# A change to a kernel

A Trainium2 kernel in Tile. Each change is traced through the code before it is run; then its result is given, and at the end why.

## The inputs

From the reference program:

~~~python
D_MODEL = 2048
BATCH = 1
SEQ = 256
DEPTH = 1
DEC_BATCH = 1
DEC_SEQ = 512
PAST_LEN = 128
H_A = 8
DK_A = 128
DV_A = 128
W_A = H_A * DV_A
CONV_DIM = 2 * H_A * DK_A + H_A * DV_A
KCONV = 5
CHUNK = 64
H_B = 8
Q_LORA = 1536
KV_LORA = 512
D_NOPE = 128
D_ROPE = 64
DV_B = 128
W_B = H_B * DV_B
Q_BLOCK = 128
ROPE_THETA = 10000.0
EPS = 1e-6
IN_SPLITS = (CONV_DIM, W_A, H_A, H_A, H_A, H_A, Q_LORA, KV_LORA, D_ROPE, W_B, D_MODEL, D_MODEL)
N_IN = sum(IN_SPLITS)
kernel_name = 'hybrid_gdn_mla_gated_encoder'
_drawn_inputs = setup_inputs
def setup_inputs(seed: int = 0) -> dict:
    key = jax.random.key(seed)
    ks = jax.random.split(key, 24)
    nrm = lambda k, shape, fan: jax.random.normal(k, shape, jnp.float32) * (fan ** -0.5)
    gain = lambda k, shape: 1.0 + 0.02 * jax.random.normal(k, shape, jnp.float32)
    def dt_bias(k):
        dt = jnp.exp(jax.random.uniform(k, (DEPTH, H_A), jnp.float32) * (math.log(0.1) - math.log(0.001)) + math.log(0.001))
        return dt + jnp.log(-jnp.expm1(-dt))
    def a_log(k):
        return jnp.log(jax.random.uniform(k, (DEPTH, H_A), jnp.float32, 1.0, 16.0))
    return {
        'x_prompt': jax.random.normal(ks[0], (BATCH, SEQ, D_MODEL), jnp.float32),
        'x_sample': jax.random.normal(ks[1], (DEC_BATCH, DEC_SEQ, D_MODEL), jnp.float32),
        'norm_in': gain(ks[2], (DEPTH, D_MODEL)),
        'w_in': nrm(ks[3], (DEPTH, D_MODEL, N_IN), D_MODEL),
        'conv_w': nrm(ks[4], (DEPTH, KCONV, CONV_DIM), KCONV),
        'a_log_f': a_log(ks[5]),
        'dt_bias_f': dt_bias(ks[6]),
        'a_log_b': a_log(ks[7]),
        'dt_bias_b': dt_bias(ks[8]),
        'o_norm_a': gain(ks[9], (DEPTH, DV_A)),
        'q_a_norm': gain(ks[10], (DEPTH, Q_LORA)),
        'w_q_b': nrm(ks[11], (DEPTH, Q_LORA, H_B * (D_NOPE + D_ROPE)), Q_LORA),
        'kv_a_norm': gain(ks[12], (DEPTH, KV_LORA)),
        'w_kv_b': nrm(ks[13], (DEPTH, KV_LORA, H_B * (D_NOPE + DV_B)), KV_LORA),
        'w_pa': nrm(ks[14], (DEPTH, W_A, D_MODEL), W_A),
        'w_pb': nrm(ks[15], (DEPTH, W_B, D_MODEL), W_B),
        'w_out': nrm(ks[16], (DEPTH, D_MODEL, D_MODEL), D_MODEL),
        'norm_f': gain(ks[17], (D_MODEL,)),
    }
def setup_inputs(seed=0):
    import zlib
    import numpy as np
    out = dict(_drawn_inputs(seed))
    spreads = {}
    factors = {'norm_in': 5.514, 'o_norm_a': 28.193, 'q_a_norm': 8.0, 'kv_a_norm': 8.0, 'norm_f': 7.974}
    for name, (base, spread) in spreads.items():
        noise = np.random.default_rng([zlib.crc32(name.encode()), seed]).standard_normal(out[name].shape)
        drawn = base * np.exp(spread * noise) if base else spread * noise
        out[name] = __import__('jax').numpy.asarray(drawn.astype(out[name].dtype))
    for name, factor in factors.items():
        out[name] = (out[name] * factor).astype(out[name].dtype)
    return out
~~~

## The kernel

This version passes the check below. Parts that the changes do not touch are left out, as marked.

~~~python
from contextlib import ExitStack
import numpy as np
import concourse.bass as bass
import concourse.tile as tile
from concourse import mybir
F32 = mybir.dt.float32
F32R = mybir.dt.float32r
AF = mybir.ActivationFunctionType
ALU = mybir.AluOpType
AX = mybir.AxisListType
PSUM = bass.MemoryType.PSUM
DRAM = bass.MemoryType.DRAM
P = 128
T = 768
NS = 512
D = 2048
KT = D // P
H = 8
NCH = T // P
SEQS = ((0, 1, 2, 3), (4, 5))
EPS = 1e-6
HALVES = ((0, 512), (512, 256))
HT = T // 2
CW = 512
WAIT = 2300.0
STEP = 3000.0
PACE = 46000.0
# ... lines 28 to 41 stand in the diff
        self.tc, self.nc, self.a = tc, tc.nc, a
        self.es = ExitStack()
        self.lo_turn = 0
        self.clock = 0.0
        self.tasks = []
        self.count = 0
        self.last_pe = None
        self.heads_on = False
        self.nosync = mybir.DependencyInfo(mybir.DependencyClass.NoSync, mybir.DependencyReason.DATA)
    def pin(self, ins, cost):
        if self.last_pe is not None:
# ... lines 53 to 58 stand in the diff
        self.pin(ins, 2.5 + (max(n, 2 * m) if rhs.dtype == F32R else 4 * max(n, m)) / 2.4)
    def tr(self, out, in_, identity):
        self.pin(self.nc.tensor.transpose(out, in_, identity), 110)
    def spawn(self, gen, wait=0.0):
        self.count += 1
        self.tasks.append((self.clock + wait, self.count, gen))
    def step_tasks(self, force=False):
# ... lines 66 to 73 left out
        try:
            w = next(t[2])
            self.tasks.append((self.clock + w, t[1], t[2]))
# ... lines 77 to 79 left out
    def run(self, main):
        for want in main:
            while self.step_tasks():
# ... lines 83 to 86 left out
    def pool(self, name, bufs=1, space=None, es=None, side=None):
        kw = {k: v for k, v in (("space", space), ("side", side)) if v is not None}
        if space is None:
            kw["reuse_waits"] = "tile"
        return (es or self.es).enter_context(self.tc.tile_pool(name=name, bufs=bufs, **kw))
    def apsum(self):
        return self.aux.tile([P, 512], F32, name="aps", tag="a")
    def evt(self):
        return self.ev.tile([P, T], F32, name="evt", tag="ev", bufs=3)
    def setup(self):
# ... lines 97 to 101 left out
        self.gin, self.gq, self.gkv, self.ona = cols[:, 0:16], cols[:, 16:28], cols[:, 28:32], cols[:, 32:33]
        self.convw = cols[:, 33:153].rearrange("p (t k) -> p t k", k=5)
        self.nf = cols[:, 153:169]
        self.ngin = c.tile([P, KT], F32, name="ngin")
# ... lines 106 to 112 left out
        self.lat_d = self.dram.tile([16, P, T], F32, name="lat_d")
# ... lines 114 to 134 left out
    def weights7(self, src):
        nc = self.nc
        raw = self.wp.tile([P, CW], F32, name="wraw", tag="wraw", bufs=3)
        nc.sync.dma_start(raw, src)
        raw = raw.rearrange("p (b c) -> p b c", b=4)
        out = []
        hi, lo = (self.wp.tile([P, CW], F32R, name=n, tag=n, bufs=3).rearrange("p (b c) -> p b c", b=4) for n in ("whi", "wlo"))
        nc.scalar.copy(hi[:, 1:], raw[:, 1:])
        nc.vector.tensor_tensor(lo[:, 1:], raw[:, 1:], hi[:, 1:].bitcast(F32), op=ALU.subtract)
        thi, tlo = (self.wq.tile([P, 4, P], F32R, name=n, bufs=2) for n in ("Thi", "Tlo"))
        t = self.scratch()
        tt = lambda o, x, y: nc.vector.tensor_tensor(o, x, y, op=ALU.subtract)
        tt(t[:, 1], raw[:, 0], raw[:, 1])
        tt(t[:, 2], raw[:, 3], raw[:, 0])
        tt(t[:, 0], raw[:, 3], t[:, 1])
        tt(t[:, 3], raw[:, 2], t[:, 0])
        nc.scalar.copy(thi, t)
        nc.gpsimd.tensor_tensor(tlo, t, thi.bitcast(F32), op=ALU.subtract)
        return (hi, lo), (thi, tlo)
    def seven(self, done, ahead):
        nc = self.nc
        n = len(self.sx)
        ps = [self.seven_ps.tile([P, 512], F32, name=f"P{i}")[:, :HT] for i in range(7)]
        for j in range(n):
            ahead()
            w = self.w7.pop(0)
            for p, (g, b, x) in zip(ps, self.SEVEN):
                hi, lo = w[g]
                xh, xl = self.sx[j][x]
                for i, (wt, xt) in enumerate(((hi, xh), (lo, xh), (hi, xl))):
                    self.mm(p, wt[:, b], xt, start=(j == 0 and i == 0), stop=(j == n - 1 and i == 2))
                    yield
            if j in self.after:
                self.after[j]()
        f = [self.feature() for _ in range(2)]
        f11, f21, f12, f22 = f[0][:, :HT], f[0][:, HT:T], f[1][:, :HT], f[1][:, HT:T]
        add = lambda eng, out, a, b: eng.tensor_tensor(out, a, b, op=ALU.add)
        s15 = self.pair()
        s1, s5 = s15[:, 0], s15[:, 1]
        nc.scalar.copy(s1, ps[0])
        add(nc.vector, f11, ps[1], s1)
        add(nc.vector, f12, ps[2], s1)
        add(nc.vector, f22, ps[3], f12)
        nc.scalar.copy(s5, ps[4])
        add(nc.vector, f21, ps[5], f22)
        add(nc.vector, f12, ps[6], f12)
        add(nc.gpsimd, f22, f22, s5)
        add(nc.gpsimd, f12, f12, s5)
        def finish():
            yield 4000
            for i in range(2):
# ... lines 186 to 191 stand in the diff
        for j in range(n):
            xa, xb = (sp.tile([P, T], F32, name=s, bufs=2) for s in ("xa", "xb"))
# ... lines 194 to 224 stand in the diff
        nc.vector.reciprocal(r, r)
        yield 24000
        for c0, m in ((0, 4), (4, 2)):
            bp = self.aux1.tile([P, 512], F32, name="bp")
            for n in range(c0, c0 + m):
                self.mm(bp[:, (n - c0) * P:(n - c0 + 1) * P], r[:, n:n + 1].broadcast_to([P, P]), self.ident, start=True, stop=True)
# ... lines 231 to 234 left out
        cv = self.pool("cv", es=self.ses)
        self.pad = cv.tile([P, 776], F32, name="pad")
        nc.gpsimd.memset(self.pad, 0.0)
    def phase0(self, pairs):
        nc, a = self.nc, self.a
        n = KT // 2
        self.wp = self.pool("wp")
        self.xa = self.pool("xa", es=self.xes, side="right")
        es = ExitStack()
        sp = self.pool("sx", es=es, side="right")
        two = lambda pool, sh, name: tuple(pool.tile(sh, F32R, name=name + x) for x in "hl")
        A = [two(self.xa, [P, HT], f"A{j}") for j in range(n)]
        B = [two(self.xa, [P, 2, HT], f"B{j}") for j in range(n)]
        S = {j: two(self.xa if j < 2 else sp, [P, 4, HT], f"S{j}") for j in list(range(2)) + list(reversed(range(2, n)))}
        self.sxt = [(A[j], B[j], S[j]) for j in range(n)]
        self.sx = []
        for j in range(n):
            d = {"A11": A[j], "A12": tuple(t[:, 0] for t in B[j]), "A22": tuple(t[:, 1] for t in B[j])}
            d.update({s: tuple(t[:, i] for t in S[j]) for i, s in enumerate(("S1", "S2", "S4", "S3"))})
            self.sx.append(d)
        self.wq = self.pool("wq", es=es)
        self.scratch = lambda: self.wq.tile([P, 4, P], F32, name="T", bufs=2)
        self.seven_ps = self.pool("p7", 1, PSUM, es)
        self.aux1 = self.pool("aux1", 1, PSUM, es)
        self.w7 = []
        steps = iter([(i, j) for i, _ in pairs for j in range(n)])
# ... lines 261 to 270 stand in the diff
                prepare()
        def ahead():
            prepare()
            if next(combos, 1) is not None:
                self.startup_done()
        def opened():
            self.startup_done = lambda: None
            ses.close()
# ... lines 279 to 282 left out
            self.sq = self.pool("sq", es=es)
            self.pair = lambda: self.sq.tile([P, 2, HT], F32, name="s15")
            self.feature = lambda: self.sq.tile([P, 776], F32, name="f", bufs=3)
            self.acc = self.sq.tile([P, T], F32, name="acc")
            self.vcol, self.qcol = (self.const.tile([P, NCH], F32, name=n) for n in ("vcol", "qcol"))
            self.one = self.const.tile([P, 1], F32, name="one")
            nc.gpsimd.memset(self.one, 1.0)
# ... lines 290 to 295 stand in the diff
        for i, done in pairs:
# ... lines 297 to 303 stand in the diff
        self.work_pools()
        self.setup2()
        self.xs = []
        for k in range(KT):
            j = k % n
            t1, t2 = (A[j], self.C[j]) if k < n else tuple(tuple(t[:, i] for t in B[j]) for i in range(2))
            self.xs.append([(0, HT) + t1, (512, HT) + t2])
    def rest_of_x(self, k0, S):
        for k in (k0, k0 + 1):
            raw = self.pad[:, 388 * (k % 2):388 * (k % 2) + HT]
            self.nc.sync.dma_start(raw, self.a["xT"][k][:, HT:])
            hi, lo = (t[:, k % 4] for t in S[k // 4])
            self.halves(hi, lo, raw, self.gin[:, k:k + 1])
            self.C.append((hi, lo))
    def first_weights(self):
        m = 4 * 96
        self.w0 = [self.weights(self.a["w0"][:, c * m:(c + 1) * m], m) for c in range(2)]
    def weights(self, src, n=CW, eng=None):
        nc = self.nc
        raw = self.wp.tile([P, CW], F32, name="wraw", tag="wraw", bufs=3)
        nc.sync.dma_start(raw[:, :n], src)
        hi = self.wp.tile([P, CW], F32R, name="whi", tag="whi", bufs=3)
        lo = self.wp.tile([P, CW], F32R, name="wlo", tag="wlo", bufs=3)
        nc.scalar.copy(hi[:, :n], raw[:, :n])
        if eng is None:
            eng = nc.gpsimd if self.lo_turn % 3 or self.heads_on else nc.vector
# ... lines 330 to 332 left out
    def project(self, src, nkt, xs, m=P, chunks=None):
        ps = self.main.tile([P, 1024], F32, name="ps", tag="ps")
        per = CW // P
        for c0 in range(0, nkt, per):
            hi, lo = chunks[c0 // per] if chunks and c0 // per < len(chunks) else self.weights(src[:, c0 * m:(c0 + per) * m], per * m)
# ... lines 338 to 348 left out
    def halves(self, dst_h, dst_l, src, g=None, eng=None):
        nc = self.nc
        if g is None:
            nc.scalar.copy(dst_h, src)
            (eng or nc.vector).tensor_tensor(dst_l, src, dst_h.bitcast(F32), op=ALU.subtract)
        else:
            nc.scalar.activation(dst_h, src, AF.Copy, scale=g)
            nc.vector.scalar_tensor_tensor(dst_l, src, g, dst_h.bitcast(F32), op0=ALU.mult, op1=ALU.subtract)
    def three(self, ps, lhs, rhs, ls, rs, start, stop):
        for i, (l, r) in enumerate(((0, 0), (0, 1), (1, 0))):
            self.mm(ps, lhs[l][ls], rhs[r][rs], start=(start and i == 0), stop=(stop and i == 2))
    def parts(self, t):
        return [(o, n, t[0][:, o:o + n], t[1][:, o:o + n]) for o, n in HALVES]
    def rows(self, col, out):
# ... lines 363 to 376 left out
    def gates(self, ps):
# ... lines 378 to 401 left out
        nc.vector.tensor_tensor(u, u, d, op=ALU.subtract)
        nc.vector.scalar_tensor_tensor(av, av, 0.0, u, op0=ALU.max, op1=ALU.add)
# ... lines 404 to 407 left out
        nc.vector.tensor_tensor(self.glo, gcol, self.ghi.bitcast(F32), op=ALU.subtract)
# ... lines 409 to 411 left out
        for i, m in enumerate((self.mUI, self.mLI, self.SL, self.SU, self.ones, self.ones)):
            o = (i % 2) * 8
            self.mm(cv[:, i], m, gcol[:, :, o:o + 8], start=True, stop=True)
# ... lines 415 to 417 left out
    def conv(self, ct, f):
        nc, pad, w = self.nc, self.pad, self.convw
        for t, n in ((0, NS), (NS, T - NS)):
            c = t + 2 + 4 * (t >= NS)
            nc.vector.tensor_tensor(pad[:, c:c + n], f[:, t:t + n], self.rstd[:, t:t + n], op=ALU.mult)
        yield 2000
# ... lines 424 to 430 stand in the diff
        nc.sync.dma_start(self.qkv_d[ct][:, NS:T], f[:, NS + 4:T + 4])
    def gdn_setup(self):
        nc, gp = self.nc, self.gp
        self.X = [gp.tile([P, NCH, P], F32, name=f"X{d}") for d in range(2)]
# ... lines 435 to 438 left out
    def gdn(self):
        nc, gp, heads, last = self.nc, self.gp, self.heads, -PACE
        for h in range(H):
            heads.append(dict(h=h, prev=heads[-1] if h else None, merged=0, left=4))
        self.spawn(self.gdn_ahead())
        for h, s in enumerate(heads):
            while h > 1 and not heads[h - 2].get("chained"):
                yield 500
            kq = s["kq"] = gp.tile([P, 2, T], F32, name="kq", bufs=2)
            for i, t in enumerate((8 + h, h)):
                nc.sync.dma_start(kq[:, i, :], self.qkv_d[t])
            yield 4000
            while not s.get("decayed") or self.clock < last + PACE or (h and not heads[h - 1].get("placed")):
                yield 500
            last = self.clock
            yield from self.gdn_front(s)
# ... lines 455 to 462 left out
    def gdn_inverse(self, s):
        gp = self.gp
        R = yield from self.gdn_blocks(s)
# ... lines 466 to 482 left out
    def gdn_decays(self, s):
        nc, gp, h = self.nc, self.gp, s["h"]
        E = s["E"] = gp.tile([P, 2, NCH, P], F32, name="E", bufs=3)
        for d in range(2):
            mask = self.minc[d].unsqueeze(1).broadcast_to([P, 3, P])
            for g0 in (0, 3):
                parts = []
# ... lines 490 to 508 left out
        for c0, n, ps in self.tposed(kT):
# ... lines 510 to 540 left out
        for c0, n, ps in self.tposed(s["kq"][:, 1, :]):
# ... lines 542 to 553 left out
        for c0, n, ps in self.tposed(vT):
            nc.vector.tensor_tensor(vs[:, c0:c0 + n, :], ps, sk[:, 0, c0:c0 + n].unsqueeze(2).broadcast_to([P, n, P]), op=ALU.mult)
        s["valued"] = True
    def gdn_blocks(self, s):
        nc, gp = self.nc, self.gp
        U, X, W, V = s["U"], self.X, self.W, self.V
# ... lines 560 to 563 left out
        rows = [slice(32 * b, 32 * b + 32) for b in range(4)]
# ... lines 565 to 583 left out
    def gdn_place(self, s, R):
        nc, X, W = self.nc, self.X, self.W
        cols = [R[:, :, 0:24].rearrange("p a (g d n) -> p d n a g", g=2, d=2)[:, d] for d in range(2)]
        for b in range(4):
            r = slice(32 * b, 32 * b + 32)
            o = 32 * (b % 2)
            dst = [X[1][r, :, r]] + [W[0][r, :, o:o + 32]] * (b < 3)
            for d, t in zip((1, 0), dst):
                nc.scalar.copy(t.rearrange("p n (a g) -> p n a g", g=2), cols[d][r])
            dst = [X[0][r, :, r]] + [W[1][r, :, o:o + 32]] * (b > 0)
            for d, t in zip((0, 1), dst):
                nc.vector.transpose(t, cols[d][r])
    def gdn_merge(self, s, d):
        nc, gp, U, X, W = self.nc, self.gp, s["U"][:, d], self.X[d], self.W[d]
        src = lambda p: slice(64 * p + 32 * d, 64 * p + 32 * d + 32)
        dst = lambda p: slice(64 * p + 32 * (1 - d), 64 * p + 32 * (1 - d) + 32)
        wc = slice(32 * d, 32 * d + 32)
        q1 = self.apsum()
        qs = s["q1s"]
        for p in range(2):
            A, B = src(p), dst(p)
            for n in range(NCH):
                self.mm(q1[B, 32 * n:32 * n + 32], U[A, n, B], W[A, n, wc], start=True, stop=True, tile_position=(A.start, B.start))
        for p in range(2):
            B = dst(p)
# ... lines 609 to 611 left out
        for p in range(2):
            A, B = src(p), dst(p)
# ... lines 614 to 617 left out
        for p in range(2):
            A, B = src(p), dst(p)
# ... lines 620 to 623 left out
        A, B = slice(64 * d, 64 * d + 64), slice(64 * (1 - d), 64 * (1 - d) + 64)
# ... lines 625 to 639 left out
    def gdn_chain(self, s, q, d):
        nc, gp, h, o = self.nc, self.gp, s["h"], s["E"][:, d]
        chunks = SEQS[q] if d == 0 else SEQS[q][::-1]
        S = None
        for step, n in enumerate(chunks):
            first, last = step == 0, step == len(chunks) - 1
# ... lines 646 to 669 left out
            if not last:
# ... lines 671 to 675 left out
                S = new
# ... lines 677 to 685 left out
    def gdn_end(self, s):
# ... lines 687 to 693 left out
        for n in range(NCH):
            nc.scalar.activation(junk, o[0][:, n, :], AF.Square, scale=rq[:, n:n + 1], accum_out=so[:, n:n + 1])
        nc.scalar.activation(so, so, AF.Sqrt, bias=self.eps, scale=1.0 / P)
        f = gp.tile([P, NCH], F32, name="f", bufs=2)
# ... lines 698 to 703 left out
        oa = self.evt()
        for c0, n, ps in self.tposed(o[0].rearrange("p n c -> p (n c)")):
            w = slice(c0 * P, (c0 + n) * P)
            nc.vector.scalar_tensor_tensor(oa[:, w], ps.rearrange("p n c -> p (n c)"), self.ona, sga[:, w], op0=ALU.mult, op1=ALU.mult)
        nc.sync.dma_start(self.oa_d[s["h"]], oa)
    def done(self, t):
        nc = self.nc
        first, dst, func = next(x for x in ((72, self.smb_d, AF.Sigmoid), (56, self.sma_d, AF.Sigmoid), (48, self.sgb_d, AF.Silu),
                                            (32, self.lat_d, None), (24, self.sga_d, AF.Silu), (0, None, None)) if t >= x[0])
        def plain(f):
            f = f[:, :T]
            if func is not None:
                nc.vector.tensor_tensor(f, f, self.rstd, op=ALU.mult)
                nc.scalar.activation(f, f, func)
            nc.sync.dma_start(dst[t - first], f)
# ... lines 719 to 725 stand in the diff
                nc.gpsimd.tensor_tensor(acc, acc, f, op=ALU.add)
            if t in (43, 47):
                yield 12000
                while not self.rooted:
                    yield 1000
# ... lines 731 to 736 stand in the diff
        raws = []
        for i in list(ids) + [None] * 2:
            if i is not None:
                t = self.evt()
                nc.sync.dma_start(t, self.lat_d[i])
                raws.append((i, t))
            if i is None or len(raws) > 2:
                i, t = raws.pop(0)
                hi, lo = place(i)
                self.halves(hi, lo, t, gain[:, i - ids[0]:i - ids[0] + 1])
                self.lat[i] = (hi, lo)
            yield 3500 if i < 12 else 0
    def park(self, i):
        return self.lp.tile([P, T], F32R, name=f"L{i}", tag=f"L{i}")
    def phase1(self):
# ... lines 752 to 755 left out
        yield from self.phase0([(i, (self.done(t), self.done(t + 1))) for i, t in enumerate(PAIRS)])
        self.ges = ExitStack()
        self.gt = self.pool("gt", es=self.ges)
        ps = yield from self.project(a["w0"], KT, self.xs, 96, chunks=self.w0)
# ... lines 760 to 783 left out
    def phase2(self):
# ... lines 785 to 788 left out
        self.lat = {}
        self.kvn = self.qn = self.kdone = False
        drams = lambda name, n, sh: [self.dram.tile(sh, F32, name=f"{name}{i}") for i in range(n)]
        self.kn_d, self.qn_d = drams("kn_d", H, [P, T]), drams("qn_d", H, [P, T])
        self.v_d, self.qr_d = drams("v_d", H, [P, NCH, P]), drams("qr_d", 4, [P, T])
# ... lines 794 to 798 left out
        def q():
            yield from self.latents(range(12), self.gq, lambda i: tuple(cp.tile([P, T], F32R, name=f"c{x}{i}") for x in "hl"))
# ... lines 801 to 818 left out
        for j in range(4):
            acc = [self.main.tile([P, 1024], F32, name="ps", tag="ps"), self.apsum()]
# ... lines 821 to 844 left out
        for j in range(4):
            ps = yield from self.project(a["w_qr"][j], 12, xs)
            raw = self.evt()
# ... lines 848 to 850 left out
        for h in range(H):
            ps = yield from self.project(a["w_qn"][h], 12, xs)
            out(ps, self.rstd, self.qn_d[h])
            if h == 3:
                self.spawn(self.early())
            if h == 6:
                yield lambda: len(self.heads) == H and all(s.get("done") for s in self.heads)
# ... lines 858 to 864 left out
    def load(self, to, i, src, place, name):
        raw = self.evt()
        self.nc.sync.dma_start(raw, src)
        if place is None:
            t = tuple(self.ap.tile([P, T], F32R, name=name + x) for x in "hl")
        else:
            t = (self.park(place), self.park(place + 1))
        self.halves(t[0], t[1], raw, eng=self.nc.gpsimd)
        to[i] = t
    def early(self):
        self.ob_d = self.dram.tile([H, P, T], F32, name="ob_d")
        self.q, self.k, self.qpe = {}, {}, {}
        for to, i, src, place, name in ((self.k, -1, self.kr_d, 0, "kpe"), (self.q, 0, self.qn_d[0], 2, "qn"),
                                        (self.k, 0, self.kn_d[0], 4, "kn"), (self.qpe, 0, self.qr_d[0], 6, "qpe")):
            self.load(to, i, src, place, name)
            yield 4000
    def attention(self):
        nc, a = self.nc, self.a
        ap = self.ap
        sc = float(192) ** -0.5
        q, k, v, qpe, ob = self.q, self.k, {}, self.qpe, {}
        kpe = k[-1]
        def loads(h):
            self.load(q, h, self.qn_d[h], 2 if h % 2 == 0 else None, "qn")
            yield 3000
            self.load(k, h, self.kn_d[h], 4 if h % 2 == 0 else None, "kn")
            yield 3000
            if h % 2 == 0:
                self.load(qpe, h // 2, self.qr_d[h // 2], 6 if h % 4 == 0 else None, "qpe")
        def two(name, sh, bufs):
            return tuple(ap.tile(sh, F32R, name=name + x, bufs=bufs) for x in "hl")
        units = [(h, t0, n, b0) for h in range(H) for t0, n, b0 in ((0, 512, 0), (0, 512, 2), (512, 256, 0))]
        full = slice(0, P)
        def scores(u):
            h, t0, n, b0 = u["u"]
            rows, keys = slice(64 * (h % 2), 64 * (h % 2) + 64), slice(t0, t0 + n)
            u["pr"] = []
            for i in range(2):
                qs = slice(t0 + (b0 + i) * P, t0 + (b0 + i + 1) * P)
                s = self.apsum()[:, :n]
                self.three(s, q[h], k[h], (full, qs), (full, keys), True, False)
                self.three(s, qpe[h // 2], kpe, (rows, qs), (rows, keys), False, True)
                m = ap.tile([P, 1], F32, name="m", bufs=4)
                nc.vector.reduce_max(m, s, axis=AX.X)
                nc.vector.tensor_scalar(m, m, -sc, None, op0=ALU.mult)
                pr = ap.tile([P, 512], F32, name="pr", bufs=6)
                z = ap.tile([P, 1], F32, name="z", bufs=4)
                nc.scalar.activation(pr[:, :n], s, AF.Exp, bias=m, scale=sc, accum_out=z)
                nc.vector.reciprocal(z, z)
# ... lines 914 to 917 left out
                u["pr"].append(pr)
                yield PAUSE
        def transposes(u):
            h, t0, n, b0 = u["u"]
            u["p"] = two("pt", [P, 4, 256], 2)
            for i, pr in enumerate(u["pr"]):
# ... lines 924 to 926 left out
                hi, lo = (t[:, :n // P, i * P:(i + 1) * P] for t in u["p"])
                self.halves(hi, lo, pt[:, :n].rearrange("p (c q) -> p c q", q=P))
                yield PAUSE
        def product(u):
            h, t0, n, b0 = u["u"]
            po = self.apsum()
            for c in range(n // P):
                for i, (l, r) in enumerate(((0, 0), (0, 1), (1, 0))):
                    self.mm(po[:, :256], v[h][l][:, t0 // P + c, :], u["p"][r][:, c, :], start=(c == 0 and i == 0), stop=(c == n // P - 1 and i == 2))
            w = slice(t0 + b0 * P, t0 + b0 * P + 256)
            nc.vector.tensor_tensor(ob[h][:, w], po[:, :256], ob[h][:, w], op=ALU.mult)
            if t0:
                nc.sync.dma_start(self.ob_d[h], ob.pop(h))
            yield PAUSE
        us = [dict(u=u) for u in units]
        for t in range(len(us) + 3):
            if t < len(us):
                h = t // 3
                if t % 3 == 0 and h + 1 < H:
                    self.spawn(loads(h + 1))
                if t % 3 == 1:
                    raw = ap.tile([P, NCH, P], F32, name="rawv")
                    nc.sync.dma_start(raw, self.v_d[h])
                    v[h] = two("v", [P, NCH, P], 2)
                    self.halves(v[h][0], v[h][1], raw, eng=nc.gpsimd)
                    ob[h] = ap.tile([P, T], F32, name="ob", bufs=2)
                    nc.sync.dma_start(ob[h], self.sgb_d[h])
                while not (h in q and h in k and h // 2 in qpe):
                    yield 300
                yield from scores(us[t])
            if 0 <= t - 2 < len(us):
                yield from transposes(us[t - 2])
            if t > 2:
                yield from product(us[t - 3])
        self.aes.close()
        self.les2.close()
        self.attended = True
    def load_halves(self, src, es, name, side=None):
        pool = self.pool(name, es=es, side=side)
        out = []
        for h in range(H):
            raw = self.evt()
            self.nc.sync.dma_start(raw, src[h])
            hi = pool.tile([P, T], F32R, name=f"{name}h{h}")
            lo = pool.tile([P, T], F32R, name=f"{name}l{h}")
            self.halves(hi, lo, raw)
            out.append(self.parts((hi, lo)))
        return out
    def phase3(self):
# ... lines 976 to 978 left out
        self.ap = self.pool("ap", es=self.aes, side="right")
        self.attended = False
        self.spawn(self.attention())
        tp = self.pool("tp", es=self.oes)
        for f in range(16):
            g = tp.tile([P, T], F32, name="g", bufs=2)
            nc.sync.dma_start(g, self.sma_d[f])
            ps = yield from self.project(a["w_pa"][f], 8, self.oa)
            nc.vector.tensor_tensor(g, ps[:, :T], g, op=ALU.mult)
            nc.sync.dma_start(pa_d[f], g)
            if f == LAST:
                yield lambda: self.attended
                op = self.pool("ob", es=bes, side="right")
                ob = [self.operands(op, h) for h in range(4)]
                tp2 = self.pool("tp2", es=tes, side="right")
                def heads():
                    yield 6000
# ... lines 996 to 1003 stand in the diff
                prepare = self.preparer([(a["w_pb7"][j], i) for j in range(8) for i in range(4)])
                prepare()
                prepare()
        self.oes.close()
        self.pes.close()
        ses = ExitStack()
        self.seven_ps = self.pool("p7", 1, PSUM, ses)
        self.feature = self.evt
        self.pair = lambda: tp2.tile([P, 2, HT], F32, name="s15")
        self.after = {}
        self.sx = [self.places(*t) for t in ob]
        mx = self.pool("mx")
        m, raws, sx = [None] * 8, [], [None] * 8
        m_d = self.dram.tile([8, P, HT], F32, name="m_d")
        def mixed(j, i, g, pa):
            def done(f):
                x = raws[j][i]
                nc.vector.tensor_tensor(g, f, g, op=ALU.mult)
                nc.vector.tensor_tensor(x, g, pa, op=ALU.add)
                if i == 0:
                    nc.sync.dma_start(m_d[j], x[:, HT:])
                elif j < 2:
                    yield 2000
                    yield from here(j)
                return
                yield
            return done
        def here(j):
            h = j - 2
            lo = [mx.tile([P, T], F32R, name=f"mX{i}{j}", tag=f"R{i}{j - 1}") for i in range(2)]
            if j < 2:
                hi = [mx.tile([P, T], F32R, name=f"mH{i}{j}") for i in range(2)]
            else:
                hi = [op.tile([P, T], F32R, name=f"mH{i}{j}", tag=f"X{i}{h}" if h < 4 else f"H{i}{h - 4}") for i in range(2)]
            m[j] = lo, hi, (mx if j < 2 else op if h < 4 else np_).tile([P, 2, 3, HT], F32R, name=f"mS{j}", tag=f"S{h}")
            sx[j] = self.places(*m[j])
            return self.combine(raws[j], *m[j])
        for j in range(8):
            raws.append([mx.tile([P, T], F32, name=f"R{i}{j}") if j < 7 else op.tile([P, T], F32, name=f"R{i}7", tag=f"H{i}2") for i in range(2)])
            tiles = [tp2.tile([P, T], F32, name=n, bufs=2) for n in ("g", "pa") * 2]
            srcs = [d[f] for f in (j, j + 8) for d in (self.smb_d, pa_d)]
            loads = iter(zip(tiles, srcs))
            def ahead(n=iter(range(4))):
                prepare()
                for _ in range((0, 1, 1, 2)[next(n)]):
                    nc.sync.dma_start(*next(loads))
            if j == 7:
                self.after = {h: (lambda h=h: self.spawn(here(h + 2))) for h in range(2)}
            yield from self.seven([mixed(j, i, *tiles[2 * i:2 * i + 2]) for i in range(2)], ahead)
        prepare = self.preparer([(a["w_out7"][j], i) for j in range(7) for i in range(8)])
        prepare()
        prepare()
        while self.tasks:
            self.step_tasks(True)
        tes.close()
        np_ = self.pool("np", es=tes, side="right")
        turn = iter(range(99))
        self.scratch = lambda: op.tile([P, 4, P], F32, name="T", tag=f"H{next(turn) % 2}3")
        self.after = {h: (lambda p=p: self.spawn(here(p))) for h, p in ((0, 5), (2, 6), (4, 7))}
        self.spawn(here(4))
        y_d = self.dram.tile([14, P, T], F32, name="y_d")
        acc = self.rstd
        self.pair = lambda: np_.tile([P, 2, HT], F32, name="s15")
        def added(f, xs):
            def done(t):
# ... lines 1069 to 1081 left out
        def last_weights(c, hi, lo):
            raw = self.wp.tile([P, CW], F32, name="wraw", tag="wraw", bufs=3)
# ... lines 1084 to 1098 left out
        for j in range(7):
            xs = []
            def ahead(n=iter(range(8))):
                prepare()
                for i in [next(n) - 6]:
                    if i >= 0:
                        xs.append(op.tile([P, T], F32, name=f"x{i}", tag=f"H{i}2"))
                        nc.sync.dma_start(xs[i], a["xT"][2 * j + i])
# ... lines 1107 to 1126 left out
        def rest_of_m():
            rs = []
            for j in range(10):
                if j < 8:
                    raw = self.evt()[:, :HT]
# ... lines 1132 to 1138 left out
        halves = [(m[k % 8][1][k // 8], m[k % 8][0][k // 8]) for k in range(KT)]
        def end(n, ps, y):
            w = slice(n * P, n * P + P)
            sp = bank()[:, 0:1]
# ... lines 1143 to 1153 left out
            for i, (f, k, t) in enumerate(yT):
                eng = nc.gpsimd if i > 2 else nc.vector
# ... lines 1156 to 1159 left out
        for n in range(NCH):
# ... lines 1161 to 1164 left out
            for k in range(KT):
                self.three(ps, halves[k], ws[k // 2], (full, w), (full, slice((k % 2) * 256, (k % 2) * 256 + 256)), k == 0, k == KT - 1)
                yield
            self.spawn(end(n, ps, y), 2600 if n < 1 else 300)
        while self.tasks:
# ... lines 1170 to 1172 left out
    def preparer(self, steps):
        steps = iter(steps)
        def prepare():
            for src, i in [next(steps, (None, 0))]:
                if src is not None:
                    self.w7.append(self.weights7(src[:, i * CW:(i + 1) * CW]))
        return prepare
    def operands(self, pool, j):
        X, Hi = ([pool.tile([P, T], F32R, name=f"{n}{i}{j}") for i in range(2)] for n in "XH")
        return X, Hi, pool.tile([P, 2, 3, HT], F32R, name=f"S{j}")
    def places(self, X, Hi, S):
        two = lambda i, o: (Hi[i][:, o:o + HT], X[i][:, o:o + HT])
        d = {"A11": two(0, 0), "S3": two(0, HT), "A12": two(1, 0), "A22": two(1, HT)}
        d.update({n: (S[:, 0, i], S[:, 1, i]) for i, n in enumerate(("S1", "S2", "S4"))})
        return d
    def combine(self, raw, X, Hi, S):
        nc = self.nc
# ... lines 1190 to 1210 stand in the diff
        yield from self.phase2()
        yield from self.phase3()
    def emit(self):
        with self.es:
# ... lines 1215 to 1227 left out
def host(inp):
    g = {k: np.asarray(v) for k, v in inp.items()}
    x = np.concatenate([g["x_sample"][0], g["x_prompt"][0]], axis=0)
    a = {"x": x, "xT": np.ascontiguousarray(x.T).reshape(KT, P, T)}
# ... lines 1232 to 1281 left out
~~~

## The check

Each version is built for the chip and then run in the instruction-level simulator with its race detector on. The run must end, and the outputs must be finite and agree with the reference within bounds. A version can fail by a data race, a semaphore race, a deadlock, NaN or inf, wrong values, a read of memory that it has not written, or a refusal by the build. The simulator fills memory that was never written with NaN and refuses most reads of bytes that still belong to an earlier tile. Tile gives a tile its slot at its first write; tiles of one tag take their slots in the order in which the code first writes them, while other ready work may be reordered; a deadlock over slots is found when the kernel is built.

## Change 1, to the kernel above

~~~diff
--- before.py
+++ after.py
@@ -28,14 +28,14 @@
 PAUSE = 1000.0
 LAST = 12
 OTHERS = range(80, 88)
+FIRST = 6
 def order():
     conv, lat = list(range(0, 24, 2)), list(range(32, 48, 2))
     silu, rest = [24, 26, 28, 30, 48, 50, 52, 54], list(range(56, OTHERS[0], 2))
-    out = lat[:3]
-    lat = lat[3:] + silu
+    out, between = lat[:FIRST], lat[FIRST:] + silu + rest
     for c in conv:
-        out += [c, lat.pop(0)]
-    return out + lat + rest
+        out += [c, between.pop(0)]
+    return out + between
 PAIRS = order()
 class Layer:
     def __init__(self, tc, a):
@@ -53,6 +53,8 @@
             pass
         self.last_pe = ins.ins.name
         self.clock += cost
+    def here_on(self, ins):
+        self.tc.add_manual_dep(ins.ins, self.last_pe, self.nosync, reason="order")
     def mm(self, out, lhsT, rhs, start, stop, **kw):
         ins = self.nc.tensor.matmul(out, lhsT, rhs, start=start, stop=stop, **kw)
         n, m = rhs.free_size(), lhsT.free_size()
@@ -186,6 +188,25 @@
                 yield from done[i](f[i])
                 yield 1000
         self.spawn(finish())
+    def ordinary(self, done, ahead):
+        nc = self.nc
+        n = KT // 2
+        ps = [self.seven_ps.tile([P, 512], F32, name=f"P{i}")[:, :HT] for i in range(4)]
+        for j in range(n):
+            ahead()
+            w = [t.rearrange("p (b c) -> p b c", b=4) for t in self.w7.pop(0)]
+            A, B, S = self.sxt[j]
+            for k, parts in enumerate(((A, [t[:, 3] for t in S]), tuple([t[:, i] for t in B] for i in range(2)))):
+                for t, x in enumerate(parts):
+                    for f, b in enumerate(((1, 0), (2, 3))[k]):
+                        for i, (l, r) in enumerate(((0, 0), (1, 0), (0, 1))):
+                            self.mm(ps[2 * f + t], w[l][:, b], x[r], start=(j == k == i == 0), stop=(j == n - 1 and k == 1 and i == 2))
+                        yield
+        for i in range(2):
+            f = self.sp.tile([P, T], F32, name="xb", bufs=2)
+            nc.scalar.copy(f[:, :HT], ps[2 * i])
+            nc.vector.tensor_copy(f[:, HT:], ps[2 * i + 1])
+            done[i](f)
     def combos(self, sp):
         nc, a = self.nc, self.a
         n = KT // 2
@@ -194,31 +215,46 @@
             ga, gb = self.gin[:, j:j + 1], self.gin[:, j + n:j + n + 1]
             nc.sync.dma_start(xa, a["xT"][j])
             nc.sync.dma_start(xb, a["xT"][j + n])
-            S = [sp.tile([P, HT], F32, name=f"S{i}") for i in range(3)]
+            St = sp.tile([P, 2, HT], F32, name="St", bufs=2)
             a11, a21, a12, a22 = xa[:, :HT], xa[:, HT:], xb[:, :HT], xb[:, HT:]
             A, B, Sj = self.sxt[j]
             stt = lambda o, x, g, y, op: nc.vector.scalar_tensor_tensor(o, x, g, y, op0=ALU.mult, op1=op)
             self.halves(A[0], A[1], a11, ga)
+            self.halves(Sj[0][:, 3], Sj[1][:, 3], a21, ga)
             nc.scalar.activation(xb, xb, AF.Copy, scale=gb)
-            stt(S[0], a21, ga, a22, ALU.add)
-            nc.gpsimd.tensor_tensor(a21, a11, a21, op=ALU.subtract)
-            stt(S[1], a11, self.ngin[:, j:j + 1], S[0], ALU.add)
             self.halves(B[0], B[1], xb.rearrange("p (b c) -> p b c", b=2))
-            nc.vector.tensor_tensor(S[2], a12, S[1], op=ALU.subtract)
-            self.halves(Sj[0][:, 1], Sj[1][:, 1], S[1], eng=nc.gpsimd)
-            self.halves(Sj[0][:, 3], Sj[1][:, 3], a21, ga)
-            self.halves(Sj[0][:, 0], Sj[1][:, 0], S[0], eng=nc.gpsimd)
-            self.halves(Sj[0][:, 2], Sj[1][:, 2], S[2], eng=nc.gpsimd)
+            stt(St[:, 0], a21, ga, a22, ALU.add)
+            stt(St[:, 1], a11, self.ngin[:, j:j + 1], St[:, 0], ALU.add)
+            self.halves(Sj[0][:, :2], Sj[1][:, :2], St, eng=nc.gpsimd)
+            nc.vector.tensor_tensor(a12, a12, St[:, 1], op=ALU.subtract)
+            self.halves(Sj[0][:, 2], Sj[1][:, 2], a12)
             yield
+        for j in range(n):
+            xa = sp.tile([P, T], F32, name="xa", bufs=2)
+            nc.sync.dma_start(xa, a["xT"][j])
+            nc.gpsimd.tensor_tensor(xa[:, HT:], xa[:, :HT], xa[:, HT:], op=ALU.subtract)
+            hi, lo = (t[:, 3] for t in self.sxt[j][2])
+            self.halves(hi, lo, xa[:, HT:], self.gin[:, j:j + 1])
+            yield
+    def first_squares(self):
+        for i in range(2):
+            f = self.feature()[:, :T]
+            self.nc.sync.dma_start(f, self.lat_d[i])
+            yield 4000
+            if i:
+                self.nc.scalar.activation(f, f, AF.Square)
+                self.nc.gpsimd.tensor_tensor(self.acc, self.acc, f, op=ALU.add)
+            else:
+                self.nc.scalar.activation(self.acc, f, AF.Square)
     def sums(self):
         nc, a = self.nc, self.a
         r2 = self.tq.tile([P, NCH, 4], F32, name="rcol2")
         for n in range(NCH):
             for i in range(4):
                 xt = self.tq.tile([P, 512], F32, name="xtok", bufs=2)
-                nc.sync.dma_start(xt, a["x"][n * P:(n + 1) * P, i * 512:(i + 1) * 512])
+                self.here_on(nc.sync.dma_start(xt, a["x"][n * P:(n + 1) * P, i * 512:(i + 1) * 512]))
                 nc.scalar.activation(xt, xt, AF.Square, accum_out=r2[:, n, i:i + 1])
-                yield 2000
+                yield 3300
         r = self.rcol
         nc.vector.reduce_sum(r, r2, axis=AX.X)
         nc.scalar.activation(r, r, AF.Sqrt, bias=self.eps, scale=1.0 / D)
@@ -261,10 +297,11 @@
         def prepare():
             for i, j in [next(steps, (None, None))]:
                 if i is not None:
-                    self.w7.append(self.weights7(a["w_in7"][i][:, j * CW:(j + 1) * CW]))
+                    self.w7.append((self.weights7 if i else self.weights)(a["w_in7"][i][:, j * CW:(j + 1) * CW]))
         prepare()
         ses = ExitStack()
-        combos = self.combos(self.pool("sp", es=ses))
+        self.sp = self.pool("sp", es=ses)
+        combos = self.combos(self.sp)
         for k in range(2):
             next(combos)
             if k == 0:
@@ -290,6 +327,7 @@
             self.rooted = False
             self.tes, self.ses = ExitStack(), es
             self.tq = self.pool("tq", es=self.tes)
+            self.spawn(self.first_squares())
             self.spawn(self.sums(), 3000)
         self.startup_done = opened
         self.after = {}
@@ -297,7 +335,7 @@
             if i == pairs[-1][0]:
                 self.after = {j: (lambda j=j: self.rest_of_x(2 * j - 4, S)) for j in range(2, 6)}
                 self.after[6] = lambda: self.first_weights()
-            yield from self.seven(done, ahead)
+            yield from (self.seven if i else self.ordinary)(done, ahead)
         while self.tasks:
             self.step_tasks(True)
         es.close()
@@ -424,7 +462,7 @@
         acc = f[:, :772]
         nc.vector.tensor_scalar(acc, pad[:, 0:772], w[:, ct, 0:1], None, op0=ALU.mult)
         for k in range(1, 5):
-            yield 1500
+            yield 2600
             nc.vector.scalar_tensor_tensor(acc, pad[:, k:k + 772], w[:, ct, k:k + 1], acc, op0=ALU.mult, op1=ALU.add)
         nc.scalar.activation(acc, acc, AF.Silu)
         nc.sync.dma_start(self.qkv_d[ct][:, 0:NS], f[:, 0:NS])
@@ -719,7 +757,7 @@
             if dst is not self.lat_d:
                 return
             acc = self.acc
-            if t in (32, 44):
+            if t == 44:
                 nc.scalar.activation(acc, f, AF.Square)
             else:
                 nc.scalar.activation(f, f, AF.Square)
@@ -731,6 +769,8 @@
                 ps = self.aux1.tile([P, 512], F32, name="bp")
                 self.latent_norm(ps, acc, *((1536, self.qcol) if t == 43 else (512, self.vcol)))
                 yield 3000
+        if t - PAIRS[0] in (0, 1):
+            return lambda f: nc.sync.dma_start(dst[t - first], f)
         return (lambda f: self.conv(t, f)) if dst is None else plain
     def latents(self, ids, gain, place):
         nc = self.nc
@@ -996,8 +1036,8 @@
                     for h, t in enumerate(ob):
                         raw = [tp2.tile([P, T], F32, name=n, bufs=2) for n in ("g", "pa")]
                         for i in range(2):
-                            nc.sync.dma_start(raw[i], self.ob_d[h + 4 * i])
-                        yield 1500
+                            self.here_on(nc.sync.dma_start(raw[i], self.ob_d[h + 4 * i]))
+                        yield 2600
                         yield from self.combine(raw, *t)
                 self.spawn(heads())
                 self.scratch = lambda: tp2.tile([P, 4, P], F32, name="T", bufs=2)
@@ -1190,21 +1230,22 @@
         xa, xb = raw
         t = self.evt().rearrange("p (b c) -> p b c", b=2)
         a11, a21, a12, a22 = xa[:, :HT], xa[:, HT:], xb[:, :HT], xb[:, HT:]
-        tt = lambda eng, o, x, y, op=ALU.subtract: eng.tensor_tensor(o, x, y, op=op)
+        tt = lambda eng, o, x, y, op=ALU.subtract: self.here_on(eng.tensor_tensor(o, x, y, op=op))
+        copy = lambda o, x: self.here_on(nc.scalar.copy(o, x))
         tt(nc.vector, t[:, 0], a21, a22, ALU.add)
         tt(nc.vector, t[:, 1], t[:, 0], a11)
-        nc.scalar.copy(Hi[1], xb)
+        copy(Hi[1], xb)
         tt(nc.gpsimd, a21, a11, a21)
-        yield 1500
-        nc.scalar.copy(S[:, 0, :2], t)
+        yield 2600
+        copy(S[:, 0, :2], t)
         tt(nc.gpsimd, X[1], xb, Hi[1].bitcast(F32))
-        yield 1500
+        yield 2600
         tt(nc.vector, S[:, 1, :2], t, S[:, 0, :2].bitcast(F32))
-        nc.scalar.copy(Hi[0], xa)
+        copy(Hi[0], xa)
         tt(nc.vector, a12, a12, t[:, 1])
-        yield 1500
+        yield 2600
         tt(nc.vector, X[0], xa, Hi[0].bitcast(F32))
-        nc.scalar.copy(S[:, 0, 2], a12)
+        copy(S[:, 0, 2], a12)
         tt(nc.vector, S[:, 1, 2], a12, S[:, 0, 2].bitcast(F32))
     def whole(self):
         yield from self.phase1()
~~~

### Trace

1. Hunks in order.
 - `order()`: `FIRST = 6`, pairs regrouped.
 - `here_on`: manual NoSync edge from an instruction to `self.last_pe`.
 - `ordinary`: four PSUM tiles `P0..P3`, plain weights for pair 0, output through `sp` tag `xb`.
 - `combos`: `St` replaces `S0..S2`; a21 goes to part 3 of S; a second loop overwrites part 3 with a11-a21.
 - `first_squares`: reads `lat_d[0]`, `lat_d[1]` into tag `f` and starts `acc`.
 - `sums`: `here_on`, yield 3300.
 - `prepare`: plain weights for i = 0; `self.sp` is named.
 - `opened` spawns `first_squares`; the pair loop picks `ordinary` for i = 0.
 - `conv`: yield 2600.
 - `done`: `acc` starts only at 44; t = 32, 33 only store.
 - `heads`: `here_on`, yield 2600.
 - `combine`: `here_on`, three yields of 2600 instead of 1500.

2. Order by hand. `out` = 32..42 (6 entries). `between` = 44, 46, 8 silu and 12 rest, which is 22. Twelve conv entries pop 12, and 10 remain: 6+24+10 = 40 pairs. `OTHERS` is 80..87, so no t is lost. `PAIRS[0]` is 32, so the special stores are `lat_d[0]` and `lat_d[1]`.

3. Does `ordinary` compute X·W? k = 0 takes A (a11) and part 3 (a21) for the two token halves, with b = 1, 0. k = 1 takes B (a12, a22) with b = 2, 3. `ps[2f+t]` gets start at j = k = i = 0, once per tile, and stop at j = 7, k = 1, i = 2. `weights7` treats raw block 0 as W12 (`raw[:,0] - raw[:,1]`) and block 1 as W11, which is consistent with f = 0 using block 1 and f = 1 using block 0. Each tile is [P, 512] F32, one 2 KiB bank, so no group's first matmul clears another's bits. Four tiles reuse tags P0..P3, and pair 1 takes them after the evacuation copies.

4. Are S parts overwritten too early? Two `next(combos)` run first, then one per `ahead`. Pair 0, step 0 produces j = 2; step 5 produces j = 7; steps 6 and 7 run the second loop for j = 0 and 1, whose part 3 `ordinary` has already read at steps 0 and 1. Pair 1, step 0 rewrites j = 2, step 5 rewrites j = 7, each ahead of the step that reads it. At step 6 the generator ends and `opened` runs, before `seven` calls `self.feature()`. `ordinary` used `self.sp` before its close. These close.

5. Is `acc` started once? `first_squares` runs at c, c+4000 and c+8000, where c is step 6 of pair 1. Pair 1 ends near c+6800 and its finish waits 4000, to c+10800. So the square into `acc` and the add of row 1 precede t = 34. Slots of `f` (bufs 3): tiles 1, 2, then seven's 3 and 4; tile 4 takes the slot of tile 1, whose last read was issued at c+4000. Closed. The time until `rooted`, which the loop at 43 checks, is longer now, but part of `sums` is left out, so nothing is concluded there.

6. `here_on`: could the NoSync edge hide a needed wait? In `sums` and `heads` the DMA destinations are not matmul operands. In `combine` the new operands are tiles other than those of the matmul in `last_pe`, as long as each call ends before the step of `seven` that reads its tiles. The target was already issued, so the edge points backwards. No cycle arises from it by itself.

7. The changed yields are the program's own clock: an instruction of a task is issued, and so takes its place in dependency order, only when `self.clock` reaches it. Question: are the operands of the first `seven` in phase 3 written before they are read? `heads()` is spawned after feature 12 (`LAST`). Features 13, 14, 15 remain. Each projection has 8 k-tiles, three matmuls on 512 and on 256 columns: 8·3·(215.8+109.2) = 7800. Total 23400. Between that and `self.seven(...)` the printed lines close pools, set names and issue no drain of `self.tasks` (`while self.tasks` stands only after the j loop).

8. Each step of `seven` costs 21 matmuls of (2.5 + 384/2.4) = 162.5, or 3412. With n = 4 in `self.sx`, step h starts at 23400 + 3412h: 23400, 26812, 30225, 33637.

9. Before the change head h took 1500 + 3·1500 = 6000 after the initial 6000: ends at 12000, 18000, 24000, 30000, each before its step. That agrees with a passing version.

10. After it, head h takes 2600 + 3·2600 = 10400: ends at 16400, 26800, 37200, 47600, plus rounding up to the next matmul at every resume. Head 0 is safe. Head 1 ends at about its step. Head 2 starts `combine` at 6000+20800+2600 = 29400, writes `S[:, 0, :2]` and `X[1]` at 32000, `Hi[0]` at 34600, `X[0]` and `S[:, 0, 2]` at 37200. Step 2 reads them all between 30225 and 33637. So `self.mm(p, wt[:, b], xt, ...)` on A11, `(Hi[0], X[0])`, is traced when nothing has written `H02`. Head 3 begins at 39800, after step 3 ended at 37050: all of its tiles `X`, `H`, `S` are read before any write.

11. Could the scheduler put the write first? The dependency is recorded in issue order, so a later write becomes write-after-read; it cannot feed the matmul. The hidden lines of `step_tasks` pick a task; the unforced call in `run` has to honour the time in `t[0]`, or the yields would mean nothing. The body of `project` is partly left out, but its cost comes from `mm`.

12. A second place of the same kind: `self.after` spawns `here(7)` after step 4, at 17062. Its last part comes at about 17225+7800 = 25025, while step 7 starts at 23887; the old figure was 21725. If the left-out loop calls `seven` with `sx` in order, `X[0]` of m[7] can be read before its write too.

13. Also in the j = 7 pass, `here(3)` writes `X[1]` (tag `R12`) about 6000 after `here(2)` starts, while `here(2)` reads R12 until 7800. The late reads do not depend on `here(3)`, so ready work can pass and no cycle is shown.

14. Weighing: the arithmetic of pair 0, the order and the squares hold. The longer yields in `heads` and `combine` outrun three projections; heads 2 and 3 are consumed unwritten on every schedule. That is met in phase 3, before step 12's fault. The forecast is a read of tiles that nothing has written.

Verdict before the run: it reads memory that it has not written, or goes out of bounds (chance of passing: 9 in 100).

### Result

The version read memory that it had not written, or went out of bounds.

~~~text
RuntimeError: Attempt to read data for sbuf tensor X01_23158 (id: 3545) accessed memory that's potentially conflicting with
  - vh_22787 (line 935, 
~~~

## Trying a fix

Steps 7 to 10 found it. `X01` is `X[0]` of head 1, due at 26800 plus rounding against 26812; its bytes still belong to attention's `vh`. The message is cut after `line 935,`. Step 12 likely holds the same slip. Reads must follow every write in issue order.

~~~diff
--- before.py
+++ after.py
@@ -1045,4 +1045,6 @@
                 prepare()
                 prepare()
+        while self.tasks:
+            self.step_tasks(True)
         self.oes.close()
         self.pes.close()
@@ -1100,5 +1102,5 @@
         turn = iter(range(99))
         self.scratch = lambda: op.tile([P, 4, P], F32, name="T", tag=f"H{next(turn) % 2}3")
-        self.after = {h: (lambda p=p: self.spawn(here(p))) for h, p in ((0, 5), (2, 6), (4, 7))}
+        self.after = {h: (lambda p=p: self.spawn(here(p))) for h, p in ((0, 5), (2, 6), (3, 7))}
         self.spawn(here(4))
         y_d = self.dram.tile([14, P, T], F32, name="y_d")
~~~

The drain issues all four `combine` calls before the first `seven`, whatever the rounding. `here(7)` starts at 13650 and ends near 22100 at most, before step 7 at 23887. The new risk is slots: its `X[1]`, tag `R16`, comes near 16250 while `here(6)` reads until about 18100. Those reads do not depend on it, and at most two `evt` tiles overlap. A later fault in left-out lines may still be hidden. Chance of passing: 77 in 100.

The patched version passed the check.

The run confirms that issuing all of `heads()` before the first `seven` cures the fault; a chip run was not made. The patch gives up the 2600 spacing for what is left of heads 1 to 3 at 23400, and their interleaving with the steps of `seven`. The drain is the idiom printed further down. The hunk for `here(7)` rests on a left-out loop, and no run tested it alone. The added `R16` overlap passed with it.

## Why change 1 failed

A read takes its data from the writes issued before it; a write issued later is ordered after that read and cannot feed it. The order in which the code issues the instructions decides this, and here the program's clock sets that order. Before the change only the margin of the shorter yields protected these lines, since no condition gated the reads. A chip would likely multiply by stale attention values and give wrong numbers.

The trace in hindsight. The forecast was right, and steps 7 to 11 reach the real cause.

Step 10 decided it, but left head 1 at "ends at about its step". Its own count leaves a margin of 12 to the start of the step, and `X[0]`, a low part, is read in the third matmul at the earliest, about 325 later. Rounding over nine resumes likely uses that up, and the message shows head 1 read unwritten. Step 14 names only "heads 2 and 3", while head 1 is met first.

Step 12's fault was not shown by a run of its own. The patched version starts `here(7)` after step 3, at 13650, so it ends by about 22100, before 23887. Step 13's overlap and step 5's wait for `rooted` stand unchanged in the patched version, which passes, so neither is a fault in this check.

To carry over. When a change lengthens the yields of a task that writes operands for a main stream, total its clock per operand, rounding included, against the step that reads it, unless a condition or a drain in the code holds that read back.
